# A change to a kernel

A Trainium2 kernel in raw Bass. Each change is traced through the code before it is run; then its result is given, and at the end why.

## The inputs

From the reference program:

~~~python
D_MODEL = 1024
BATCH = 1
SEQ = 256
DEPTH = 2
HY_WIDTH = 768
HY_EMB = 33
HY_FFN = 64
HY_FAST_DECAY_PCT = 0.3
HY_SLOW_DECAY_PCT = 1.5
HY_TARGET = 1e-2
HEAD_DIM = 64
ATT_GROUPS = ((128, 1), (512, 4), (2048, 16))
HEADS_PER_GROUP = 4
N_HEADS = HEADS_PER_GROUP * len(ATT_GROUPS)
ATT_WIDTH = N_HEADS * HEAD_DIM
ATT_OUT = HEADS_PER_GROUP * HEAD_DIM
ROPE_THETA = 10000.0
N_BRANCHES = 2
IN_SPLITS = (3 * HY_WIDTH, ATT_WIDTH, ATT_WIDTH, ATT_WIDTH, D_MODEL, D_MODEL)
IN_COLS = sum(IN_SPLITS)
N_EXPERTS = 16
N_GROUPS = 4
EXPERTS_PER_GROUP = N_EXPERTS // N_GROUPS
TOP_K = 2
D_EXPERT = 512
NORM_EPS = 1e-6
MASK_VALUE = -1e30
kernel_name = "hybrid_hyena_dilated_attn_grouped_moe_encoder"
_drawn_inputs = setup_inputs
def setup_inputs(seed: int = 0) -> dict:
    key = jax.random.key(seed)
    ks = iter(jax.random.split(key, 32))
    def nrm(shape, scale):
        return jax.random.normal(next(ks), shape, jnp.float32) * scale
    D, E, F = D_MODEL, N_EXPERTS, D_EXPERT
    C3 = 3 * HY_WIDTH
    return {
        "x": nrm((BATCH, SEQ, D), 1.0),
        "c": nrm((BATCH, D), 1.0),
        "norm1_g": 1.0 + nrm((DEPTH, D), 0.02),
        "norm2_g": 1.0 + nrm((DEPTH, D), 0.02),
        "w_ada": nrm((DEPTH, D, 6 * D), D ** -0.5),
        "b_ada": nrm((DEPTH, 6 * D), 0.02),
        "w_in": nrm((DEPTH, D, IN_COLS), D ** -0.5),
        "w_sc": nrm((DEPTH, 3, C3), 3 ** -0.5),
        "b_sc": nrm((DEPTH, C3), 0.02),
        "hf_w1": nrm((DEPTH, HY_EMB, HY_FFN), HY_EMB ** -0.5),
        "hf_b1": nrm((DEPTH, HY_FFN), 0.1),
        "hf_w2": nrm((DEPTH, HY_FFN, HY_FFN), HY_FFN ** -0.5),
        "hf_b2": nrm((DEPTH, HY_FFN), 0.1),
        "hf_w3": nrm((DEPTH, HY_FFN, HY_FFN), HY_FFN ** -0.5),
        "hf_b3": nrm((DEPTH, HY_FFN), 0.1),
        "hf_w4": nrm((DEPTH, HY_FFN, 2 * HY_WIDTH), 0.01),
        "hf_freq": 1.0 + nrm((DEPTH, HY_FFN), 0.01),
        "hy_bias": nrm((DEPTH, HY_WIDTH), 0.5),
        "w_br_h": nrm((DEPTH, HY_WIDTH, D), HY_WIDTH ** -0.5),
        "w_br_a": nrm((DEPTH, ATT_OUT, D), ATT_OUT ** -0.5),
        "w_out": nrm((DEPTH, D, D), D ** -0.5),
        "router_w": nrm((D, E), D ** -0.5),
        "router_bias": nrm((E,), 0.01),
        "moe_w1": nrm((DEPTH, E, D, F), D ** -0.5),
        "moe_w3": nrm((DEPTH, E, D, F), D ** -0.5),
        "moe_w2": nrm((DEPTH, E, F, D), F ** -0.5),
        "final_g": 1.0 + nrm((D,), 0.02),
    }
def setup_inputs(seed=0):
    import zlib
    import numpy as np
    out = dict(_drawn_inputs(seed))
    spreads = {}
    factors = {'hf_freq': 8.0, 'final_g': 2.796}
    for name, (base, spread) in spreads.items():
        noise = np.random.default_rng([zlib.crc32(name.encode()), seed]).standard_normal(out[name].shape)
        drawn = base * np.exp(spread * noise) if base else spread * noise
        out[name] = __import__('jax').numpy.asarray(drawn.astype(out[name].dtype))
    for name, factor in factors.items():
        out[name] = (out[name] * factor).astype(out[name].dtype)
    return out
~~~

## The kernel

This version passes the check below. Parts that the changes do not touch are left out, as marked.

~~~python
from collections import deque
from contextlib import ExitStack
import numpy as np
import concourse.bass as bass
from concourse import mybir
F32 = mybir.dt.float32
I32 = mybir.dt.int32
ALU = mybir.AluOpType
ACT = mybir.ActivationFunctionType
AX = mybir.AxisListType
P = 128
D = 1024
SEQ = 256
DEPTH = 2
NT = SEQ // P
ND = D // P
HY = 768
NH_CH = HY // P
NSC = 3 * NH_CH
EMB = 33
FFN = 64
HD = 64
HALF = HD // 2
GROUPS = 3
HPG = 4
HEADS = GROUPS * HPG
GW = HPG * HD
RADIUS = 64
DILATION = (1, 4, 16)
CLASSES = DILATION[1]
CLASS = SEQ // CLASSES
KEYS = SEQ + 2 * CLASS
UNITS = NT * HPG
NE = 16
NG = 4
EPG = NE // NG
TOP_K = 2
FE = 512
NF = FE // P
EPS = 1e-6
NEG = -1e30
FIXED = ((0, NE - 1), (1, NE - 2))
FIRST = FIXED[0]
CAP_FIRST = 64
RANKED = NE - 2 * len(FIXED)
PLAN = (((0, 3), (11, 1)), ((2, 2), (8, 1), (9, 1)), ((1, 3), (10, 1)), ((3, 2), (6, 1), (7, 1)), ((4, 2), (5, 2)))
STEPS = len(FIXED) + len(PLAN)
RANKS = [()] * len(FIXED) + [tuple(r for r, _ in step) for step in PLAN]
TILES = [(0, 0, 1, 1)] * len(FIXED) + [tuple(e for e, (_, n) in enumerate(step) for _ in range(n)) for step in PLAN]
MOE = [(s, m, e) for s in range(STEPS) for m in range(3) for e in range(max(TILES[s]) + 1)]
TURNS = 2
W = 512
HW2 = HY // 2
TAPS = SEQ + 1
FOLD = P + 1
SCALE = HD ** -0.5
N_ADA = 6 * D // W
IN_A = 9
N_EARLY = 4
N_LATE = 10
FILTER_C = 5
TAPS_STEP, SPECTRA_STEP = 3, 5
RING = 6
EXTRA = 2 * RING
TABLE, TAIL, ROWS = EXTRA + 4, EXTRA + 5, EXTRA + 6
LAST = {(0, EXTRA): 3, (0, EXTRA + 1): 3, (0, EXTRA + 2): 1, (0, EXTRA + 3): 1, (1, EXTRA + 2): 3, (1, EXTRA + 3): 3}
C_ID = 0
C_ONE = C_ID + P
C_T = C_ONE + P
C_CT = C_T + 2 * NT
C_ST = C_CT + NT * P
C_IC = C_ST + NT * P
C_NYQ = C_IC + NT * FOLD
C_IS = C_NYQ + FOLD
C_COS = C_IS + NT * FOLD
C_SIN = C_COS + SEQ
C_MASK = C_SIN + 2 * SEQ
C_TRI = C_MASK + NT * KEYS
C_IOTA = C_TRI + P
C_DESC = C_IOTA + P
C_STEP = C_DESC + NE
C_BASE = C_STEP + STEPS
C_CAP = C_BASE + NE
C_RBASE = C_CAP + NE
C_RCAP = C_RBASE + NE
C_UP = C_RCAP + NE
C_TWO = C_UP + EPG * EPG
C_ONCE = C_TWO + EPG
C_FOLD = C_ONCE + EPG
C_ALL = C_FOLD + NE
R_N1 = 0
R_WSC = R_N1 + ND
R_BSC = R_WSC + 3 * NSC
R_HYB = R_BSC + NSC
R_ALL = R_HYB + NH_CH
INV2PI = float(np.float32(1.0 / (2.0 * np.pi)))
MAGIC = 1.5 * 2.0 ** 23
N_MLP = 6
N_REST = 3
N_SMALL = 5 * DEPTH + 2
TWOPI_HI = 6.28125
TWOPI_LO = float(2.0 * np.pi - 6.28125)
PI_SAFE = 3.1415925
def constants():
# ... lines 105 to 125 left out
    tab[:, C_COS:C_COS + SEQ] = np.tile(np.cos(ang), (P // HALF, 1))
    tab[:, C_SIN:C_SIN + SEQ] = -np.tile(np.sin(ang), (P // HALF, 1))
    tab[:, C_SIN + SEQ:C_SIN + 2 * SEQ] = np.tile(np.sin(ang), (P // HALF, 1))
# ... lines 129 to 167 left out
def trunk_kernel(nc, t, out):
    with ExitStack() as ctx:
        def sb(name, shape, dt=F32):
            return ctx.enter_context(nc.sbuf_tensor(name, shape, dt))
        def sem(name):
            return ctx.enter_context(nc.semaphore(name))
# ... lines 174 to 177 left out
        hT = sb("hT", [P, ND, SEQ])
        g2b = sb("g2b", [P, D])
        LATE = 2 * 8 * W
# ... lines 181 to 183 left out
        def beside():
            a = wide[:, at[0]:at[0] + late[0]]
            at[0] += late.popleft()
            return a
# ... lines 188 to 197 left out
        KX = hy[:, 4 * HY:5 * HY]
# ... lines 199 to 217 left out
        modT = sb("modT", [P, 6 * ND])
        A1 = sb("A1", [P, ND])
# ... lines 220 to 233 left out
        AREA = 6656
# ... lines 235 to 237 left out
        def region(size):
            a = area[:, cut[0]:cut[0] + size]
            cut[0] += size
            assert cut[0] <= AREA, cut[0]
            return a
# ... lines 243 to 270 left out
        cut[0] = 0
        hg = hT[:, :, 0:P]
        sel = region(NT * P).rearrange("p (t s) -> p t s", t=NT)
        selg = [region(NT * P).rearrange("p (t s) -> p t s", t=NT) for _ in range(2)]
# ... lines 275 to 304 left out
        gscore, grank, chosen = [region(NT * NG).rearrange("p (t g) -> p t g", t=NT) for _ in range(3)]
        xT = hT[:, :, :].rearrange("p k n -> p (k n)").rearrange("p (t k s) -> p t k s", t=NT, k=ND)
        def row(i, tt):
            a = rt_at + (i * NT + tt) * NE
            return area[:, a:a + NE + 4]
        fing = g1b
        def hw4(l, b, n):
            rows = slice(l * FFN, (l + 1) * FFN)
            if l == 0:
                return taps0[rows, b * HY + n * HW2:b * HY + (n + 1) * HW2]
            if (b, n) == (1, 1):
                return hT[rows, 0:HW2 // P, P:SEQ]
            return ((rates, vec_rows), (attended,))[b][n][rows, 0:HW2]
        bank = [ctx.enter_context(nc.psum_tensor(f"bank{i}", [P, 512], F32)) for i in range(8)]
# ... lines 319 to 363 left out
        v_vec = sem("v_vec")
        v_ada = sem("v_ada")
        p_mod = sem("p_mod")
        v_mod = sem("v_mod")
        v_A1 = sem("v_A1")
        v_A2 = sem("v_A2")
        p_fil = sem("p_fil")
        v_fu = sem("v_fu")
        a_fh = sem("a_fh")
        p_kt = sem("p_kt")
        v_kt = sem("v_kt")
        p_ks = sem("p_ks")
        a_ks = sem("a_ks")
        v_kx = sem("v_kx")
        a_sq = sem("a_sq")
        v_xn = sem("v_xn")
        p_tr = sem("p_tr")
        v_hT = sem("v_hT")
        p_u = sem("p_u")
        a_u = sem("a_u")
        v_u = sem("v_u")
        v_fold = sem("v_fold")
        p_qk = sem("p_qk")
        v_qk = sem("v_qk")
        p_v = sem("p_v")
        a_v = sem("a_v")
        p_s = sem("p_s")
        v_s = sem("v_s")
        a_p = sem("a_p")
        v_p = sem("v_p")
        p_pt = sem("p_pt")
        a_pt = sem("a_pt")
        p_o = sem("p_o")
        a_yat = sem("a_yat")
        p_zt = sem("p_zt")
        a_zt = sem("a_zt")
        p_z = sem("p_z")
# ... lines 401 to 445 left out
        def spill_sems(tag):
            return {n: sem(f"{n}_{tag}") for n in (
                "x_in", "x_sel", "x_hg", "x_ahg", "x_vhg", "x_up", "x_sil", "x_act", "x_turn", "x_aturn",
                "x_down", "x_yS", "x_sc", "x_acc")}
# ... lines 450 to 467 left out
        for L in range(DEPTH):
# ... lines 469 to 472 left out
        def place_blocks():
            landings = [0] * len(halves)
            free = [(u, None) for u in range(EXTRA)]
            for key in loads:
                L, kind, b, half = key
                if kind == "moe":
# ... lines 479 to 485 left out
                    u, old = free.pop(0)
                    while (L, u) in LAST and b[0] > LAST[L, u]:
                        u, old = free.pop(0)
                    plan[key] = halves[u], u, landings[u] + 16, [old]
                    free.append((u, key))
                else:
                    at = {u: i for i, (u, _) in enumerate(free)}
                    r = min((r for r in range(RING) if 2 * r in at and 2 * r + 1 in at),
                            key=lambda r: max(at[2 * r], at[2 * r + 1]))
                    olds = [free[at[2 * r + h]][1] for h in range(2)]
# ... lines 496 to 501 left out
        def slot(L, kind, b, half=None):
            space, u, value, _ = plan[L, kind, b, half]
            return space, slot_in[u], value
        def released(L, kind, b, half):
            if kind == "ada":
                return (p_ada, b + 1) if L == 0 and b < N_EARLY else (v_ada, L * N_ADA + b + 1)
            if kind == "next":
                return v_ada, (L + 1) * N_ADA + b + 1
# ... lines 510 to 525 left out
        def acc(L, n):
            if N_EARLY <= n < N_LATE:
                return acc_main[n % 2]
            return (acc_next if L or n >= N_LATE else acc_start)[n % 2]
        def rate_bank(l, n):
            return filter_bank(l, n) if l else bank[1 + n]
        def spectra_after(L, c):
            u = 2 * (c - FILTER_C)
            return range(u, u + 2) if L == 0 and c >= FILTER_C and u < 8 else ()
        def taps_after(L, c):
            return range(4 + 2 * c, 6 + 2 * c) if L == 0 and c < 2 else ()
        def nyquist_after(L, c):
            return L == 0 and c == FILTER_C + 4
        def taps_in(L, s, spot):
            return range(4 * spot, 4 * spot + 4) if L + 1 < DEPTH and s == TAPS_STEP else ()
        def spectra_in(L, s, spot):
            return range(4 * spot, 4 * spot + 4) if L + 1 < DEPTH and s == SPECTRA_STEP else ()
        def nyquist_in(L, s):
            return L + 1 < DEPTH and s == SPECTRA_STEP + 1
        def filter_bank(L, n):
            return bank[(5, 4 if L else 7)[n]]
# ... lines 547 to 550 left out
        def settle(eng):
            eng.sem_inc(s_settled, 1)
        block = ctx.enter_context(nc.Block())
        @block.sync
        def _(sp):
# ... lines 556 to 561 left out
            for L, kind, b, half in loads:
# ... lines 563 to 585 left out
                elif kind == "moe":
                    s, m, e = b
                    if (m, e, half) == (0, 0, 0) and s >= len(FIXED):
                        if s == len(FIXED):
                            sp.wait_ge(v_order, L + 1)
# ... lines 591 to 610 left out
        def _(pool):
# ... lines 612 to 625 left out
            for L in range(DEPTH):
# ... lines 627 to 642 left out
                for j in range(4):
                    half = slice(64 * (j % 2), 64 * (j % 2) + 64)
                    pool.dma_start(modT[half, (3 + j // 2) * ND:(4 + j // 2) * ND],
                                   mod_rows[32 * j:32 * j + 1, :].rearrange("a (p k) -> a p k", k=ND)).then_inc(s_gbias, 16)
                if L + 1 < DEPTH:
# ... lines 648 to 660 left out
        def _(pe):
            def mm(dst, lhsT, rhs, start, stop):
                return pe.matmul(dst, lhsT, rhs, start=start, stop=stop, skip_group_check=True)
            def keep_clock(b, n):
                for _ in range(n):
                    mm(bank[b][:, 0:2 * P], ident, cst[:, C_ID:C_ID + 2 * P], True, True)
            def keep_clock_short(b, n):
                for _ in range(n):
                    mm(bank[b][:, 0:P], ident, ident, True, True)
            for L in range(DEPTH):
                def landed(kind, b):
                    w, landing, value = slot(L, kind, b)
                    pe.wait_ge(landing, value)
                    return w
                def block_of(kind, b):
                    return landed(kind, b)[:, :].rearrange("p (k f) -> p k f", f=W)
# ... lines 677 to 690 left out
                        for j in range(4):
                            last = mm(bank[0 if l else 6][:, n * 4 + j:n * 4 + j + 1], part[:, j * P:(j + 1) * P],
                                      ones[:, 0:1], True, True)
                        last.then_inc(p_mod, 1)
                def ada(n):
                    w = block_of("ada", n)
                    if n >= 1:
                        pe.wait_ge(v_ada, n)
                    for h in range(2):
                        for j in range(4):
                            k = h * 4 + j
                            last = mm(bank[4][32 * j:32 * j + 32, :], cpad[:, k, :], w[:, k, :], h == 0, h == 1)
                    last.then_inc(p_ada, 1)
                def transposes_to_h():
                    pe.wait_ge(v_xn, L + 1)
                    pe.wait_ge(a_xn1, L + 1)
                    for k in range(ND):
                        for tt in range(NT):
                            last = pe.transpose(bank[k // 2][:, (k % 2) * SEQ + tt * P:(k % 2) * SEQ + (tt + 1) * P],
                                                xn[:, tt, k * P:(k + 1) * P], ident)
                        if k % 2:
                            last.then_inc(p_tr, 1)
                def rates_to_all(l):
                    if l == 0:
                        pe.wait_ge(s_rates, 16 * 2)
                    for n in range(2):
                        last = mm(rate_bank(l, n)[:, 0:HW2], ones[32 * n:32 * n + 1, :], rates[32 * n:32 * n + 1, :],
                                  True, True)
                    last.then_inc(p_fil, 1)
                def taps(u, l):
                    if u == 0:
                        pe.wait_ge(a_fh, 3)
                        pe.wait_ge(s_taps, (1, 5)[l] * 16)
                        pe.wait_ge(a_dec, 8 * l + (1, 8)[l])
                    b, lt, n = u // (2 * NT), u // 2 % NT, u % 2
                    if u >= 2:
                        pe.wait_ge(v_kt, l * 12 + u - 1)
# ... lines 728 to 732 left out
                def spectrum(u, l):
                    b, m, n = u // 4, u // 2 % 2, u % 2
                    if u < 2:
                        pe.wait_ge(v_kt, (l + 1) * 12)
                        pe.wait_ge(s_tab, 16)
                    else:
                        pe.wait_ge(a_ks, l * 8 + u - 1)
                    mm(filter_bank(l, n)[:, 0:HW2], (ctab, stab)[b][:, m, :],
                       decays[l][:, b, (m + b) % 2, n * HW2:(n + 1) * HW2], True, True).then_inc(p_ks, 1)
                if L == 0:
# ... lines 743 to 745 left out
                    mm(bank[7][:, 0:TAPS], hw1[:, :, :].rearrange("k l n -> k (l n)"), zpos[0:EMB, :], True, True)\
                        .then_inc(p_fil, 1)
                    keep_clock(3, 3)
                    pe.wait_ge(s_c, 16)
                    pe.transpose(bank[0][:, 0:ND], crow, ident[0:ND, 0:ND]).then_inc(p_c, 1)
                    pe.wait_ge(s_mlp23, 16 * 2)
                    for s, w in ((1, hw2), (2, hw3)):
# ... lines 753 to 757 left out
                        last.then_inc(p_fil, 1)
                        keep_clock(3, 4)
                    rates_to_all(0)
                    pe.wait_ge(v_c, 2)
# ... lines 762 to 764 left out
                    taps(1, 0)
                    keep_clock_short(3, 7)
                    ada(1)
                    taps(2, 0)
                    taps(3, 0)
                    pe.wait_ge(s_small, 16 * N_SMALL)
                    for l in range(DEPTH):
                        pe.transpose(bank[6][:, l * P:l * P + R_ALL], vrows[l][:, :], ident[0:R_ALL, 0:R_ALL])
                    pe.transpose(bank[6][:, DEPTH * P:DEPTH * P + DEPTH * 6 * ND], brow[:, :],
                                 ident[0:DEPTH * 6 * ND, 0:DEPTH * 6 * ND]).then_inc(p_vec, 1)
                    keep_clock(3, 4)
                    ada(2)
                    pe.wait_ge(v_vec, 4)
                    ada_post(0)
                    ada_post(1)
                    transposes_to_h()
                    ada_post(2)
                    keep_clock(7, 4)
                    ada(3)
                    keep_clock_short(7, 3)
                    ada_post(3)
                    keep_clock(7, 2)
                    keep_clock_short(7, 2)
                else:
                    keep_clock(6, 12)
                    keep_clock_short(6, 2)
                    transposes_to_h()
                for c in range(NSC):
                    w = block_of("in", c // 4)
                    if c >= 4:
                        pe.wait_ge(v_u, L * NSC + c - 3)
                    for k in range(ND):
                        if c == 0 and k % 2 == 0:
                            pe.wait_ge(v_hT, L * 4 + k // 2 + 1)
                        last = mm(bank[c % 4][:, 0:SEQ], w[:, k, (c % 4) * P:(c % 4 + 1) * P], hT[:, k, :],
                                  k == 0, k == ND - 1)
                    last.then_inc(p_u, 1)
                    for u in taps_after(L, c):
                        taps(u, L)
                    for u in spectra_after(L, c):
                        spectrum(u, L)
                    if c in (9, 13, 16):
                        ada_post(4 + (c - 8) // 4)
                def project(g):
                    col = NSC * P + g * GW
                    b, o = col // W, col % W
                    w = block_of("in", b)
                    if g >= 2:
                        pe.wait_ge(v_qk, L * 6 + g - 1)
                    for xx in range(2):
                        for k in range(ND):
                            for hh in range(HPG):
                                a = o + hh * HD + xx * HALF
                                last = mm(bank[4 + g % 2][hh * HALF:(hh + 1) * HALF, xx * SEQ:(xx + 1) * SEQ],
                                          w[:, k, a:a + HALF], hT[:, k, :], k == 0, k == ND - 1)
                    last.then_inc(p_qk, 1)
                def conv_turn():
                    pe.wait_ge(v_kx, (L + 1) * 2)
                    pe.wait_ge(v_fold, (L + 1) * NH_CH)
                    for tt in range(NT):
                        for half in range(2):
                            for j in range(3):
                                c = half * 3 + j
                                last = pe.transpose(bank[tt * 2 + half][:, j * P:(j + 1) * P],
                                                    folded[:, c, tt, :], ident)
                            last.then_inc(p_zt, 1)
                def conv_spectrum(u):
                    m, n = u // 2, u % 2
                    if u == 0:
                        pe.wait_ge(a_zt, (L + 1) * 4)
                    if u >= 2:
                        pe.wait_ge(v_z, L * 4 + u - 1)
                    for s, tab in enumerate((ctab, stab)):
                        last = mm(bank[2 * (u % 2) + s][:, 0:HW2], tab[:, m, :],
                                  ztok[:, (m + s) % 2, n * HW2:(n + 1) * HW2], True, True)
                    last.then_inc(p_z, 1)
                def conv_back(c):
                    if c == 0:
                        pe.wait_ge(v_z, (L + 1) * 4)
                    if c >= 4:
                        pe.wait_ge(v_y, L * NH_CH + c - 3)
                    part = slice(c * P, (c + 1) * P)
                    even, odd = bank[c % 4][:, 0:FOLD], bank[c % 4][:, FOLD:2 * FOLD]
                    mm(bank[c % 4][:, 0:2 * FOLD], Ks[:, 0, part], istab_both, True, False)
                    mm(even, Kr[:, 0, part], ictab[:, 0, :], False, False)
                    mm(even, Ks[:, 1, part], istab[:, 1, :], False, True)
                    last = mm(odd, Kr[:, 1, part], ictab[:, 1, :], False, True)
                    last.then_inc(p_y, 1)
# ... lines 853 to 873 left out
                def near_values():
                    w = block_of("in", 7)
                    for tt in range(NT):
                        for k in range(ND):
                            last = mm(bank[6][:, tt * GW:(tt + 1) * GW], hT[:, k, tt * P:(tt + 1) * P], w[:, k, GW:W],
                                      k == 0, k == ND - 1)
                    last.then_inc(p_v, 1)
                def class_values(pair):
                    w = block_of("in", 8)
                    for r in range(2 * pair, 2 * pair + 2):
                        for k in range(ND):
                            for g in range(2):
                                last = mm(bank[(7, 4)[pair]][g * CLASS:(g + 1) * CLASS, r % 2 * GW:(r % 2 + 1) * GW],
                                          hT[:, k, :].rearrange("p (j r) -> p r j", r=CLASSES)[:, r, :],
                                          w[:, k, g * GW:(g + 1) * GW], k == 0, k == ND - 1)
                    last.then_inc(p_v, 1)
# ... lines 890 to 907 left out
                def turn_prob(u):
                    pe.wait_ge(v_p, L * UNITS + u + 1)
                    if u:
                        pe.wait_ge(a_pt, L * UNITS + u)
                    for b in range(KEYS // P):
                        last = pe.transpose(bank[5][:, b * P:(b + 1) * P], prob[:, u, b * P:(b + 1) * P], ident)
                    last.then_inc(p_pt, 1)
                def values(u):
                    tt, hh = u // HPG, u % HPG
                    pe.wait_ge(a_pt, L * UNITS + u + 1)
                    rows, cols = slice(hh % 2 * HD, hh % 2 * HD + HD), slice(hh * HD, (hh + 1) * HD)
                    o = hh // 2 * SEQ + tt * P
                    for kt in range(NT):
                        mm(bank[6][rows, o:o + P], v0[:, kt, cols], pT[:, kt * P:(kt + 1) * P], kt == 0, False)
                    for c in range(2):
                        last = mm(bank[6][rows, o + c * CLASS:o + (c + 1) * CLASS], v12[:, 2 * tt + c, cols],
                                  pT[:, SEQ + c * CLASS:SEQ + (c + 1) * CLASS], False, True)
                    last.then_inc(p_o, 1)
                def gate(q, tt, half):
                    w = block_of("in", IN_A + q)
                    if q >= 1 and half == 0:
                        pe.wait_ge(a_gate, L * 8 + 2 * q + tt - 1)
                    for k in range(4 * half, 4 * half + 4):
                        last = mm(bank[(7, 4)[tt]][:, :], hT[:, k, tt * P:(tt + 1) * P], w[:, k, :],
                                  k == 0, k == ND - 1)
                    if half:
                        last.then_inc(p_gate, 1)
# ... lines 935 to 954 left out
                def branch(q, w, src, ks, o):
                    for tt in range(NT):
                        if q >= 1:
                            pe.wait_ge(v_br, L * 8 + 2 * q + tt - 1)
                        for k in range(ks):
                            last = mm(bank[2 + tt][:, :], src[:, k, tt * P:(tt + 1) * P], w[:, k, o:o + W],
                                      k == 0, k == ks - 1)
                        last.then_inc(p_br, 1)
# ... lines 963 to 985 left out
                if L + 1 < DEPTH:
                    pe.wait_ge(v_A1, L + 2)
                def turn_x(tt):
                    pe.wait_ge(v_wo, L * 4 + NT + tt + 1)
                    columns = x[:, tt, :].rearrange("p (m k) -> p k m", k=ND)
                    for k in range(ND):
                        last = pe.transpose(bank[4 + 2 * tt + k // 4][:, (k % 4) * P:(k % 4 + 1) * P],
                                            columns[:, k, :], ident)
                        if k % 4 == 3:
                            last.then_inc(p_tr, 1)
                def route(tt):
                    for r in range(2):
                        if r == 0:
                            pe.wait_ge(v_ra, L + 1)
                            pe.wait_ge(v_xT, L * NT + tt + 1)
                        else:
                            pe.wait_ge(a_xT, L * NT + tt + 1)
                        for j in range(4):
                            k = 4 * r + j
                            last = mm(bank[tt][32 * j:32 * j + 32, 0:P], routerA[:, k, :], xT[:, tt, k, :],
                                      r == 0, r == 1)
                    last.then_inc(p_part, 1)
# ... lines 1008 to 1034 left out
                def gather(s):
                    pe.wait_ge(v_sel, L * STEPS + s + 1)
                    if s >= 2:
                        pe.wait_ge(v_acc, (L * STEPS + s - 2) * 4 + 2)
                    for k in range(ND):
                        for tt in range(NT):
                            last = mm(bank[2 + k // 4][:, (k % 4) * P:(k % 4 + 1) * P], xn[:, tt, k * P:(k + 1) * P],
                                      sel[:, tt, :], tt == 0, tt == NT - 1)
                        if k % 4 == 3:
                            last.then_inc(p_hg, 1)
# ... lines 1045 to 1063 left out
                def turn(s):
                    n = L * STEPS + s
                    pe.wait_ge(v_act, n + 1)
                    for f in range(NF):
                        last = pe.transpose(bank[0][:, f * P:(f + 1) * P], act[:, f::NF], ident)
                    last.then_inc(p_actT, 1)
                    for tt in range(NT):
                        last = pe.transpose(bank[1][:, tt * P:(tt + 1) * P], selg[s % 2][:, tt, :], ident)
                    last.then_inc(p_selT, 1)
# ... lines 1073 to 1091 left out
                def scatter(s):
# ... lines 1093 to 1095 left out
                    for tt in range(NT):
                        for h in range(2):
# ... lines 1098 to 1103 left out
                            if L + 1 < DEPTH and k == 2 and s + 1 in (TAPS_STEP, TAPS_STEP + 1):
                                pe.wait_ge(v_kt, (L + 1) * 12 + 4 * (s + 2 - TAPS_STEP))
                            if L + 1 < DEPTH and k == 2 and s + 1 in (SPECTRA_STEP, SPECTRA_STEP + 1):
                                pe.wait_ge(a_ks, (L + 1) * 8 + 4 * (s + 2 - SPECTRA_STEP))
                            k += 1
                            mm(bank[2 + 2 * tt + h][:, :], selT[:, tt * P:(tt + 1) * P],
                               yS[:, h * W:(h + 1) * W], True, True).then_inc(p_sc, 1)
                def next_filter(s, spot):
                    if L + 1 < DEPTH and (s, spot) == (TAPS_STEP - 1, 0):
                        pe.wait_ge(v_acc, (L * STEPS + s - 1) * 4)
                        rates_to_all(L + 1)
                    if taps_in(L, s, spot) or spectra_in(L, s, spot):
                        pe.wait_ge(v_acc, (L * STEPS + s - 1 + spot) * 4)
                    for u in taps_in(L, s, spot):
                        taps(u, L + 1)
                    for u in spectra_in(L, s, spot):
                        spectrum(u, L + 1)
                keep_clock_short(7, 2)
                pe.wait_ge(a_xn, L + 1)
                gather(0)
# ... lines 1124 to 1142 left out
                with pe.If(over > 0):
                    X = spill[L]
# ... lines 1145 to 1187 left out
        def _(sc):
# ... lines 1189 to 1197 left out
            for L in range(DEPTH):
                vT = vTs[L]
                def squares():
                    for tt in range(NT):
                        last = sc.activation(xn[:, tt, :], x[:, tt, :], ACT.Square, scale=D ** -0.5,
                                             accum_out=ss[:, tt:tt + 1])
                    last.then_inc(a_chain, 1)
                    sc.wait_ge(a_chain, L * 4 + 1)
                    sc.activation(rs[:, :], ss[:, :], ACT.Sqrt, bias=eps[:, :]).then_inc(a_sq, 1)
                def spectrum_kept(u, l):
                    b, m, n = u // 4, u // 2 % 2, u % 2
                    sc.wait_ge(p_ks, l * 8 + u + 1)
                    sc.activation((Kr, Ks)[b][:, m, n * HW2:(n + 1) * HW2], filter_bank(l, n)[:, 0:HW2], ACT.Copy)\
                      .then_inc(a_ks, 1)
                def decay(l):
                    sc.wait_ge(p_fil, 4 + l)
                    for b in range(2):
                        for lt in range(NT):
                            for n in range(2):
                                at = C_T + b * NT + lt
                                sc.activation(decays[l][:, b, lt, n * HW2:(n + 1) * HW2], rate_bank(l, n)[:, 0:HW2], ACT.Exp,
                                              scale=cst[:, at:at + 1]).then_inc(a_dec, 1)
                sc.wait_ge(v_layer, L + 1)
                if L == 0:
                    for s in range(3):
                        sc.wait_ge(v_fu, s + 1)
                        sc.activation(fh[:, :], fu, ACT.Sin).then_inc(a_fh, 1)
                    decay(0)
                    sc.wait_ge(s_x, 16 * NT)
                    squares()
                else:
                    sc.wait_ge(v_ss, L)
                    sc.activation(rs[:, :], ss[:, :], ACT.Sqrt, bias=eps[:, :]).then_inc(a_sq, 1)
                sc.wait_ge(v_rs, L + 1)
                sc.activation(xn[:, 1, :], x[:, 1, :], ACT.Copy, scale=rs[:, 1:2]).then_inc(a_xn1, 1)
                for c in range(NSC):
                    sc.wait_ge(p_u, L * NSC + c + 1)
                    if c >= 2 * NH_CH + 1:
                        sc.wait_ge(v_u, L * NSC + c)
                    dst = x0T[:, c, :] if c < NH_CH else zvT[:, c - NH_CH, :] if c < 2 * NH_CH else tmp[:, 0:SEQ]
                    sc.activation(dst, bank[c % 4][:, 0:SEQ], ACT.Identity,
                                  bias=vT[:, R_BSC + c:R_BSC + c + 1],
                                  scale=vT[:, R_WSC + NSC + c:R_WSC + NSC + c + 1]).then_inc(a_u, 1)
                    for u in spectra_after(L, c):
                        spectrum_kept(u, L)
                for tt in range(NT):
                    for half in range(2):
                        sc.wait_ge(p_zt, L * 4 + 2 * tt + half + 1)
                        sc.activation(ztok[:, tt, half * HW2:(half + 1) * HW2],
                                      bank[tt * 2 + half][:, 0:HW2], ACT.Copy).then_inc(a_zt, 1)
                def weigh(tt):
                    sc.wait_ge(v_s, L * NT + tt + 1)
                    for u in range(tt * HPG, (tt + 1) * HPG):
                        last = sc.activation(prob[:, u, :], prob[:, u, :], ACT.Exp, bias=stat[:, 2, u:u + 1],
                                             scale=SCALE, accum_out=stat[:, 1, u:u + 1])
                    last.then_inc(a_p, 1)
                def keep_values(n, dst, src):
                    sc.wait_ge(p_v, L * 3 + n + 1)
                    sc.activation(dst.rearrange("p a n -> p (a n)"), src[:, :], ACT.Copy).then_inc(a_v, 1)
                def open_gate(q, tt):
                    if q >= 2:
                        sc.wait_ge(v_br, L * 8 + 2 * (q - 2) + tt + 1)
                    sc.wait_ge(p_gate, L * 8 + 2 * q + tt + 1)
                    sc.activation(sg[:, q % 2, tt, :], bank[(7, 4)[tt]][:, :], ACT.Sigmoid).then_inc(a_gate, 1)
# ... lines 1262 to 1287 left out
                def square_part(n, tt):
                    sc.wait_ge(v_wo, L * 4 + 2 * n + tt + 1)
                    return sc.activation(merged[:, tt, n * W:(n + 1) * W], x[:, tt, n * W:(n + 1) * W], ACT.Square,
                                         scale=D ** -0.5, accum_out=ssq[:, n, tt:tt + 1])
                def root(tt):
                    sc.wait_ge(a_chain, L * 4 + 3 + tt)
                    return sc.activation(rs[:, tt:tt + 1], ssq[:, 1, tt:tt + 1], ACT.Sqrt, bias=sse[:, tt:tt + 1])
                def keep_xT(tt):
                    sc.wait_ge(p_tr, L * 8 + 4 + 2 * tt + 2)
                    sc.activation(xT[:, tt, 4:ND, :].rearrange("p k s -> p (k s)"), bank[5 + 2 * tt][:, :], ACT.Copy)\
                      .then_inc(a_xT, 1)
                def keep_part(tt):
                    sc.wait_ge(p_part, L * NT + tt + 1)
                    sc.activation(part[:, tt, :], bank[tt][:, 0:P], ACT.Copy).then_inc(a_part, 1)
# ... lines 1302 to 1314 left out
                for tt in range(NT):
                    last = sc.activation(xn[:, tt, :].rearrange("p (k m) -> p k m", k=ND),
                                         x[:, tt, :].rearrange("p (m k) -> p k m", k=ND), ACT.Copy,
                                         scale=rs[:, tt:tt + 1])
                last.then_inc(a_xn, 1)
                def rows_to_h():
                    for k in range(4):
                        last = sc.activation(hg[:, k, :], bank[2][:, k * P:(k + 1) * P], ACT.Identity,
                                             bias=modT[:, 3 * ND + k:3 * ND + k + 1], scale=A2[:, k:k + 1])
                    return last
                sc.wait_ge(p_hg, L * STEPS * 2 + 1)
                rows_to_h().then_inc(a_hg, 1)
                for s in range(STEPS):
                    n = L * STEPS + s
                    sc.wait_ge(p_up, n * 2 + 1)
                    sc.activation(sil, bank[0][:, :], ACT.Silu).then_inc(a_sil, 1)
                    if L + 1 < DEPTH and s == TAPS_STEP - 1:
                        decay(L + 1)
                    for u in spectra_in(L, s, 0):
# ... lines 1334 to 1347 left out
                with sc.If(over > 0):
                    X = spill[L]
# ... lines 1350 to 1358 left out
                            def rows_in(name, part):
                                return t[name][L, e, :, :].rearrange("(p k) f -> p k f", p=P)[:, part * half_k:(part + 1) * half_k, :]
                            def columns_in(part):
                                return t["moe_w2"][L, e, :, :].rearrange("(p k) f -> p k f", p=P)[:, part * half_f:(part + 1) * half_f, :]
# ... lines 1363 to 1382 left out
                sc.activation(stat[:, 10, 0:1], eps[:, :], ACT.Sqrt)
                used = ((sil, actT[:, :, :].rearrange("p f s -> p (f s)")), (hT[:, 0:4, P:SEQ], hT[:, 4:ND, P:SEQ]))
                for tt in range(NT):
                    for h in range(2):
                        sc.wait_ge(v_acc, ((L + 1) * STEPS - 1) * 4 + 2 * tt + h + 1)
                        last = sc.activation(used[tt][h], x[:, tt, h * W:(h + 1) * W], ACT.Square, scale=D ** -0.5,
                                             accum_out=ssq[:, h, tt:tt + 1])
                last.then_inc(a_chain, 1)
            sc.wait_ge(v_ss, DEPTH)
            sc.activation(rs[:, :], ss[:, :], ACT.Sqrt, bias=eps[:, :]).then_inc(a_sq, 1)
            sc.wait_ge(v_fin, 1)
            sc.wait_ge(v_rs, DEPTH + 1)
            sc.activation(xn[:, 0, 0:W], x[:, 0, 0:W], ACT.Copy, scale=rs[:, 0:1]).then_inc(a_chain, 1)
            for n, (tt, h) in enumerate(((0, 1), (1, 1))):
                sc.wait_ge(v_fin, 2 * n + 2)
# ... lines 1398 to 1400 left out
        def _(dv):
# ... lines 1402 to 1404 left out
            def halved(link):
                link(dv.tensor_scalar(sse[:, :], ss[:, :], EPS, -0.5, ALU.add, ALU.mult))
            def rsqrt(link):
                link(dv.reciprocal(rs[:, :], rs[:, :]))
                link(dv.tensor_tensor(sse[:, :], sse[:, :], rs[:, :], ALU.mult))
                link(dv.tensor_tensor(sse[:, :], sse[:, :], rs[:, :], ALU.mult))
                link(dv.scalar_tensor_tensor(rs[:, :], sse[:, :], 1.5, rs[:, :], ALU.add, ALU.mult))
            def link(ins):
                count[0] += 1
                ins.then_inc(v_chain, 1)
                dv.wait_ge(v_chain, count[0])
            for L in range(DEPTH):
                vT = vTs[L]
                def ada_copy(n):
                    dv.wait_ge(p_ada, n + 1)
                    if n >= 2:
                        dv.wait_ge(p_mod, n - 1)
                    dv.tensor_copy(acc(L, n), bank[4][:, :]).then_inc(v_ada, 1)
                def ada_part(n, k, l=L, kind="ada"):
# ... lines 1424 to 1426 left out
                    if k == 0:
                        dv.wait_ge(landing, value)
                        if n >= 2 or kind == "next":
                            dv.wait_ge(p_mod, l * N_ADA + n - 1)
                        link(dv.tensor_scalar(part, wk, c, None, ALU.mult))
# ... lines 1432 to 1435 left out
                def ada_parts(first, start, stop):
                    for i in range(start, stop):
                        ada_part(first + i // ND, i % ND)
                def ada_gate(n):
                    if n // 2 in (2, 5):
                        g = g1b if n // 2 == 2 else g2b
                        cols = slice((n % 2) * W, (n % 2 + 1) * W)
                        dv.wait_ge(s_gbias, L * 96 + 32)
                        dv.wait_ge(p_mod, L * N_ADA + n + 1)
                        dv.tensor_tensor(g[:, cols], bank[7 if n < N_LATE else 1][:, :], g[:, cols], ALU.add).then_inc(v_mod, 1)
                def norm():
                    if L:
                        dv.wait_ge(a_chain, L * 4 + 1)
                        dv.tensor_tensor(ss[:, :], ssq[:, 0, :], ssq[:, 1, :], ALU.add).then_inc(v_ss, 1)
                        dv.wait_ge(v_ss, L)
                    else:
                        dv.wait_ge(a_sq, 1)
                    halved(link)
                    dv.wait_ge(a_sq, L * 2 + 1)
                    rsqrt(link)
                    dv.sem_inc(v_rs, 1)
                    return dv.tensor_scalar(xn[:, 0, :], x[:, 0, :], rs[:, 0:1], None, ALU.mult)
                def to_h():
                    for j in range(4):
                        dv.wait_ge(p_tr, L * 8 + j + 1)
                        for k in (2 * j, 2 * j + 1):
                            last = dv.tensor_scalar(hT[:, k, :], bank[j][:, (k % 2) * SEQ:(k % 2 + 1) * SEQ],
                                                    A1[:, k:k + 1], modT[:, k:k + 1], ALU.mult, ALU.add)
                        last.then_inc(v_hT, 1)
                def angle(s):
                    dv.wait_ge(p_fil, s + 1)
                    if s:
                        dv.wait_ge(a_fh, s)
                    link(dv.tensor_scalar(fu, bank[7][:, 0:TAPS], hvT[:, s:s + 1], hvT[:, 3:4], ALU.add, ALU.mult))
                    link(dv.tensor_scalar(fk, fu, INV2PI, MAGIC, ALU.mult, ALU.add))
                    link(dv.tensor_scalar(fk, fk, MAGIC, None, ALU.subtract))
                    link(dv.scalar_tensor_tensor(fu, fk, -TWOPI_HI, fu, ALU.mult, ALU.add))
                    link(dv.scalar_tensor_tensor(fu, fk, -TWOPI_LO, fu, ALU.mult, ALU.add))
                    dv.tensor_scalar(fu, fu, PI_SAFE, -PI_SAFE, ALU.min, ALU.max).then_inc(v_fu, 1)
                def shift_and_scale(l):
                    dv.wait_ge(p_mod, l * N_ADA + N_EARLY)
                    cols = slice(0, 2 * ND)
                    link(dv.tensor_tensor(modT[:, cols], bank[0 if l else 6][:, cols], bT[:, l, cols], ALU.add))
                    dv.scalar_tensor_tensor(A1[:, :], modT[:, ND:2 * ND], 1.0, vTs[l][:, R_N1:R_N1 + ND],
                                            ALU.add, ALU.mult).then_inc(v_A1, 1)
                    dv.wait_ge(v_A1, l + 1)
                def decayed(u, l):
                    b, lt, n = u // (2 * NT), u // 2 % NT, u % 2
                    dv.wait_ge(a_dec, 8 * l + u + 1)
                    dv.wait_ge(p_kt, l * 8 + u + 1)
                    taps = decays[l][:, b, lt, n * HW2:(n + 1) * HW2]
                    dv.tensor_tensor(taps, filter_bank(l, n)[:, 0:HW2], taps, ALU.mult).then_inc(v_kt, 1)
                def butterfly(l, half):
                    d = decays[l]
                    a, b = ((d[:, 0, :, :], d[:, 1, :, :]), (d[:, :, 0, :], d[:, :, 1, :]))[half]
                    dv.wait_ge(v_kt, l * 12 + 8 + 2 * half)
                    dv.tensor_tensor(a, a, b, ALU.add).then_inc(v_kt, 1)
                    dv.wait_ge(v_kt, l * 12 + 9 + 2 * half)
                    dv.scalar_tensor_tensor(b, b, -2.0, a, ALU.mult, ALU.add).then_inc(v_kt, 1)
                def nyquist_row(l):
                    dv.wait_ge(a_ks, (l + 1) * 8)
                    link(dv.tensor_copy(KX[:, :], Kr[:, 0, :]))
                    dv.tensor_copy(KX[0:1, :], Ks[0:1, 0, :]).then_inc(v_kx, 1)
                    dv.wait_ge(v_kx, l * 2 + 1)
                    dv.memset(Ks[0:1, 0, :], 0.0).then_inc(v_kx, 1)
# ... lines 1501 to 1531 left out
                for c in range(NSC):
# ... lines 1533 to 1550 left out
                    for u in taps_after(L, c):
                        decayed(u, L)
                    if L == 0 and c in (2, 3):
                        butterfly(0, c - 2)
                    if c and nyquist_after(L, c - 1):
                        nyquist_row(L)
                    if c >= 2:
# ... lines 1558 to 1560 left out
                def keep_rows():
                    dv.wait_ge(p_mod, L * N_ADA + 10)
                    dv.wait_ge(v_z, (L + 1) * 4)
                    dv.tensor_copy(mod_rows, bank[6][:, :]).then_inc(v_sh, 1)
                def second_shift_and_scale():
                    dv.wait_ge(s_gbias, L * 96 + 96)
                    cols = slice(3 * ND, 5 * ND)
                    link(dv.tensor_tensor(modT[:, cols], modT[:, cols], b2[:, L, :, :].rearrange("p a k -> p (a k)"),
                                          ALU.add))
                    dv.scalar_tensor_tensor(A2[:, :], modT[:, 4 * ND:5 * ND], 1.0, n2[:, L, :],
                                            ALU.add, ALU.mult).then_inc(v_A2, 1)
                    dv.wait_ge(v_A2, L + 1)
                    link(dv.tensor_tensor(shifted, router[:, :, :],
                                          modT[:, 3 * ND:4 * ND].unsqueeze(2).to_broadcast([P, ND, NE]), ALU.mult))
                    dv.tensor_reduce(shift_sum, shifted.rearrange("p k e -> p e k"), AX.X, ALU.add).then_inc(v_sh, 1)
                def rope(g):
# ... lines 1577 to 1610 left out
                def conv_out(c):
                    dv.wait_ge(p_y, L * NH_CH + c + 1)
                    even, odd = bank[c % 4][:, 0:FOLD], bank[c % 4][:, FOLD:2 * FOLD]
                    near, far, hyb = zvT[:, c, 0:P], zvT[:, c, P:SEQ], vT[:, R_HYB + c:R_HYB + c + 1]
                    dv.scalar_tensor_tensor(near, near, hyb, even[:, 1:FOLD], ALU.mult, ALU.add)
                    link(dv.scalar_tensor_tensor(far, far, hyb, even[:, P - 1::-1], ALU.mult, ALU.add))
                    dv.tensor_tensor(near, near, odd[:, 1:FOLD], ALU.add)
                    link(dv.tensor_tensor(far, far, odd[:, P - 1::-1], ALU.subtract))
                    dv.tensor_tensor(x0T[:, c, :], x0T[:, c, :], zvT[:, c, :], ALU.mult).then_inc(v_y, 1)
# ... lines 1620 to 1663 left out
                def next_sums(first, stop):
                    for n in range(first, stop if L + 1 < DEPTH else first):
                        for k in range(ND):
                            ada_part(n, k, L + 1, "next")
# ... lines 1668 to 1692 left out
                def add_to_x(n, tt):
                    dv.wait_ge(p_wo, L * 4 + 2 * n + tt + 1)
                    cols = slice(n * W, (n + 1) * W)
                    link(dv.tensor_tensor(mtmp, bank[2 * n + tt][:, :], g1b[:, cols], ALU.mult))
                    dv.tensor_tensor(x[:, tt, cols], x[:, tt, cols], mtmp, ALU.add).then_inc(v_wo, 1)
                    dv.wait_ge(v_wo, L * 4 + 2 * n + tt + 1)
                def keep_xT(tt):
                    dv.wait_ge(p_tr, L * 8 + 4 + 2 * tt + 1)
                    dv.tensor_copy(xT[:, tt, 0:4, :].rearrange("p k s -> p (k s)"), bank[4 + 2 * tt][:, :])\
                      .then_inc(v_xT, 1)
# ... lines 1703 to 1722 left out
                def per_group(r):
                    return r.rearrange("p (a e) -> p a e", e=EPG)
# ... lines 1725 to 1754 left out
                def first_two(r):
                    return rb[r][:, :, FIRST[0]:FIRST[1] + 1:FIRST[1] - FIRST[0]].unsqueeze(3)\
                        .to_broadcast([P, NT, 2, CAP_FIRST])
                def halves(a):
                    return a.rearrange("p t (j s) -> p t j s", j=2)
# ... lines 1760 to 1763 left out
                def select(s):
                    b = s % 2
                    for tt in range(NT):
                        dv.tensor_scalar(selg[b][:, tt, :], iota, where[:, s, tt:tt + 1], token[:, 2, tt:tt + 1],
                                         ALU.is_equal, ALU.mult)
                        last = dv.tensor_scalar(selh[:, tt, :], iota, where[:, s, NT + tt:NT + tt + 1],
                                                token[:, 3, tt:tt + 1], ALU.is_equal, ALU.mult)
                    link(last)
                    link(dv.tensor_tensor(selg[b], selg[b], selh, ALU.add))
                    dv.tensor_scalar(sel, selg[b], 0.0, None, ALU.is_gt).then_inc(v_sel, 1)
                def rows_to_h():
                    for k in range(4, ND):
                        last = dv.tensor_scalar(hg[:, k, :], bank[3][:, (k - 4) * P:(k - 3) * P], A2[:, k:k + 1],
                                                modT[:, 3 * ND + k:3 * ND + k + 1], ALU.mult, ALU.add)
                    return last
                def accumulate(s):
                    n = L * STEPS + s
                    k = 0
                    for tt in range(NT):
                        for h in range(2):
                            cols = slice(h * W, (h + 1) * W)
                            dv.wait_ge(p_sc, n * 4 + k + 1)
                            if n:
                                dv.wait_ge(v_acc, (n - 1) * 4 + k + 1)
                            k += 1
                            dv.tensor_tensor(x[:, tt, cols], x[:, tt, cols], bank[2 + 2 * tt + h][:, :], ALU.add)\
                              .then_inc(v_acc, 1)
# ... lines 1791 to 1799 left out
                def inner(a):
                    return a.unsqueeze(2).to_broadcast([P, NE, NE])
                def outer(a):
                    return a.unsqueeze(1).to_broadcast([P, NE, NE])
                def both(a):
                    return a.unsqueeze(1).to_broadcast([P, NT, NE])
# ... lines 1806 to 1865 left out
                with dv.If(over > 0):
                    X = spill[L]
# ... lines 1868 to 1905 left out
            L = DEPTH
# ... lines 1907 to 1919 left out
_INS = ["x", "c", "norm1_g", "norm2_g", "w_ada", "b_ada", "w_in", "w_sc", "b_sc", "hf_w1", "hf_b1", "hf_w2", "hf_b2",
        "hf_w3", "hf_b3", "hf_w4", "hf_freq", "hy_bias", "w_br_h", "w_br_a", "w_out", "router_w", "router_bias",
        "moe_w1", "moe_w3", "moe_w2", "final_g"]
def kernel(**inputs):
# ... lines 1924 to 1927 left out
    for name in _INS:
        a = np.ascontiguousarray(inputs[name])
        arrays[f"in_{name}_dram"] = a
        t[name] = nc.dram_tensor(f"in_{name}_dram", a.shape, mybir.dt.from_np(a.dtype), kind="ExternalInput").ap()
    for name, a in zip(("cst", "decay", "zpos"), constants()):
        arrays[f"in_{name}_dram"] = a
        t[name] = nc.dram_tensor(f"in_{name}_dram", a.shape, F32, kind="ExternalInput").ap()
    out = nc.dram_tensor("out_0_dram", (1, SEQ, D), F32, kind="ExternalOutput").ap()
# ... lines 1936 to 1939 left out
~~~

## The check

Each version is built for the chip and then run in the instruction-level simulator with its race detector on. The run must end, and the outputs must be finite and agree with the reference within bounds. A version can fail by a data race, a semaphore race, a deadlock, NaN or inf, wrong values, a read of memory that it has not written, or a refusal by the build. The simulator fills memory that was never written with NaN and refuses most reads of bytes that still belong to an earlier tile. The race detector takes semaphore waits and drains, with what follows from them, as order. Queue order serves between TensorE's matmuls and transposes, except in the row-tile case below; on another engine it does not order a compute instruction's write after an earlier compute instruction's read, whatever the distance. It also counts as data races, when nothing orders them, two engines on one PSUM bank and 32-partition quadrant, reads included; two matmuls from different row tiles of one tiling mode into one bank and quadrant; and two Pool instructions in which different Q7 cores both read or both write the same 16 partitions, the cores being counted from each operand's start partition. A wait on an engine's compute instruction covers its earlier compute instructions. Most reads of SBUF or PSUM bytes last written under another tensor's name are refused, padding included.

## Change 1, to the kernel above

~~~diff
--- before.py
+++ after.py
@@ -379,6 +379,7 @@
         v_xn = sem("v_xn")
         p_tr = sem("p_tr")
         v_hT = sem("v_hT")
+        a_hT = sem("a_hT")
         p_u = sem("p_u")
         a_u = sem("a_u")
         v_u = sem("v_u")
@@ -786,16 +787,16 @@
                     keep_clock(7, 2)
                     keep_clock_short(7, 2)
                 else:
-                    keep_clock(6, 12)
-                    keep_clock_short(6, 2)
+                    keep_clock(6, 8)
+                    keep_clock_short(6, 3)
                     transposes_to_h()
                 for c in range(NSC):
                     w = block_of("in", c // 4)
                     if c >= 4:
                         pe.wait_ge(v_u, L * NSC + c - 3)
                     for k in range(ND):
-                        if c == 0 and k % 2 == 0:
-                            pe.wait_ge(v_hT, L * 4 + k // 2 + 1)
+                        if c == 0:
+                            pe.wait_ge((v_hT, a_hT)[k % 2], L * 4 + k // 2 + 1)
                         last = mm(bank[c % 4][:, 0:SEQ], w[:, k, (c % 4) * P:(c % 4 + 1) * P], hT[:, k, :],
                                   k == 0, k == ND - 1)
                     last.then_inc(p_u, 1)
@@ -1230,6 +1231,12 @@
                     sc.activation(rs[:, :], ss[:, :], ACT.Sqrt, bias=eps[:, :]).then_inc(a_sq, 1)
                 sc.wait_ge(v_rs, L + 1)
                 sc.activation(xn[:, 1, :], x[:, 1, :], ACT.Copy, scale=rs[:, 1:2]).then_inc(a_xn1, 1)
+                sc.wait_ge(v_A1, L + 1)
+                for j in range(4):
+                    sc.wait_ge(p_tr, L * 8 + j + 1)
+                    k = 2 * j + 1
+                    sc.activation(hT[:, k, :], bank[j][:, SEQ:2 * SEQ], ACT.Identity, bias=modT[:, k:k + 1],
+                                  scale=A1[:, k:k + 1]).then_inc(a_hT, 1)
                 for c in range(NSC):
                     sc.wait_ge(p_u, L * NSC + c + 1)
                     if c >= 2 * NH_CH + 1:
@@ -1458,10 +1465,8 @@
                 def to_h():
                     for j in range(4):
                         dv.wait_ge(p_tr, L * 8 + j + 1)
-                        for k in (2 * j, 2 * j + 1):
-                            last = dv.tensor_scalar(hT[:, k, :], bank[j][:, (k % 2) * SEQ:(k % 2 + 1) * SEQ],
-                                                    A1[:, k:k + 1], modT[:, k:k + 1], ALU.mult, ALU.add)
-                        last.then_inc(v_hT, 1)
+                        dv.tensor_scalar(hT[:, 2 * j, :], bank[j][:, 0:SEQ], A1[:, 2 * j:2 * j + 1],
+                                         modT[:, 2 * j:2 * j + 1], ALU.mult, ALU.add).then_inc(v_hT, 1)
                 def angle(s):
                     dv.wait_ge(p_fil, s + 1)
                     if s:
~~~

### Trace

1. The diff, hunk by hunk.
- Hunk 1 adds semaphore `a_hT`.
- Hunk 2 (PE): at L = 1, `keep_clock(6, 12)` becomes `keep_clock(6, 8)` and the short form goes from 2 to 3. At c = 0, PE now waits before every k: on `v_hT` for even k, on `a_hT` for odd k, both to `L * 4 + k // 2 + 1`.
- Hunk 3 (ACT) adds a wait on `v_A1`, then four activations over `bank[j][:, SEQ:2 * SEQ]` into `hT[:, 2j+1, :]`, each with a wait on `p_tr` and an increment of `a_hT`.
- Hunk 4 (DVE): `to_h` keeps only even k, reading `bank[j][:, 0:SEQ]`, with `v_hT` incremented per j.

2. Semaphore `a_hT`: is it counted consistently? ACT increments it four times per layer. At L = 0, k = 1, 3, 5, 7 wait for 1, 2, 3, 4. At L = 1 they wait for 5, 6, 7, 8. `v_hT` also rises four times a layer, and k = 0, 2, 4, 6 wait for L*4 + 1..4. One engine increments each, so the counts agree. The total number of semaphores cannot be formed from the printed lines; one is added.

3. The keep_clock calls write `bank[6]` only, with the same operand shapes as before. Only their number changes at L = 1. The short form writes 128 of the 256 columns in the same bank. No wait goes away with them, so this place closes.

4. Can the new ACT waits deadlock? ACT stands at `sc.wait_ge(v_A1, L + 1)` after incrementing `a_xn1`, which PE needs for `transposes_to_h`. At L = 0, `v_A1` comes from `shift_and_scale(0)`, which waits for `p_mod` 4. PE reaches that through `ada_post(3)`, whose predecessors need `v_ada`, `v_vec`, `v_xn`, `a_xn1`, `a_fh` and `a_dec`. ACT has issued its share of these already (three Sins, `decay(0)`, the xn1 copy). ACT's next duty is the `p_u` loop, which PE starts only after hT. The body of `ada_post` is partly left out, but the printed waits show no cycle. At L = 1, PE's `v_A1 >= L + 2` wait during layer 0 shows the value 2 is given early.

5. Operands of the activation: is each legal and written? The input is fp32 PSUM [128, 256] within one 2 KiB bank (bytes 1024 to 2047), and ScalarE may read PSUM. The bias `modT[:, k:k+1]` and scale `A1[:, k:k+1]` are [128, 1] in SBUF. `modT` columns 0:16 are written by the linked DVE add before the `v_A1` increment, and A1 by the incrementing instruction itself, so the wait covers both. The function scale*in + bias equals the former A1*x + mod. Column k = 7 for j = 3 lies inside both. The values agree.

6. WAR on hT by ACT: are earlier readers of hT finished? At L = 1, `p_tr >= 8 + j + 1` is incremented by a PE transpose, and a wait on it covers PE's earlier reads, including `hg` and `xT`. ACT's own scratch Square into `hT[:, 4:ND, P:SEQ]` is followed by `a_chain`, DVE's wait on it in `norm`, `v_ss`, and ACT's `sc.wait_ge(v_ss, L)`. That order closes through DVE.

7. Which banks does each engine touch after a given `p_tr`? PE puts k = 2j into columns 0:256 of `bank[j]` and k = 2j+1 into columns 256:512 of the same bank, then increments `p_tr` once. For j = 0 at L = 0 both readers wait for `p_tr` 1:
- DVE: `dv.tensor_scalar(hT[:, 0, :], bank[0][:, 0:SEQ], ...)`.
- ACT: `sc.activation(hT[:, 1, :], bank[0][:, SEQ:2 * SEQ], ...)`.
Both span 128 partitions, hence all four quadrants of bank 0. The destinations in hT are disjoint, so only the bank matters.

8. Does something order the two reads? ACT's waits before its read are `v_rs` L+1, `v_A1` L+1 and `p_tr` j+1. `v_rs` and `v_A1` come from DVE instructions other than the `to_h` reads; only `v_hT` marks those, and ACT never waits on it. In the other direction, DVE's `to_h` waits only on `p_tr`, never on `a_hT`. For j = 1 (`p_tr` 2, bank 1), a middle trip, nothing is added. For j = 3 at L = 1 (`p_tr` 12, bank 3) it is the same pair again. The Trainium skill's PSUM page states that a ScalarE read against a VectorE read in one bank and quadrant raises `PSUM_COLLISION`, disjoint columns included. The check counts reads as well. The suspicion stands on every j and in both layers.

9. A second place: PE's first matmul at c = 0. Before, the `v_hT` wait for k = 0 came after both reads of bank 0. Now k = 0 waits only for `v_hT` L*4+1, and `mm(bank[0][:, 0:SEQ], ..., True, False)` writes bank 0. ACT's read of `bank[0][:, 256:512]` is covered only by the `a_hT` wait for k = 1, which stands after that write is issued. So a TensorE write and a ScalarE read of bank 0 are unordered, another conflict of the same kind. For c = 1, 2, 3 (banks 1 to 3), PE has passed all `a_hT` waits of c = 0, so those close.

10. hT data for PE: k odd is awaited by `a_hT` at c = 0, and all later uses follow on the PE queue. Later ACT work on hT (`keep_xT`, `rows_to_h`) lies behind `p_tr` and `p_hg`, after PE's reads. This place closes.

11. Weighing: counts, values and progress hold. The split by column halves leaves both engines reading the same bank after the same `p_tr` value with no edge between them, on every schedule that the detector judges by waits. The PE write of step 9 is second. Met first is the ACT against DVE read of bank 0 at L = 0. The forecast is a data race in the form of a PSUM bank conflict.

Verdict before the run: it fails with a data race (chance of passing: 3 in 100).

### Result

The version failed with a data race.

~~~text
PsumBankConflict: PSUM bank conflict (core 0): DVE READ(bank0) and the earlier Activation READ(bank0) both use PSUM bank 0, partitions 0-31, and nothing orders them: the earlier instruction is Activation instruction #24 and engine DVE is only synchronized with Activation instructions through #23.
Prior Instruction I-5974 : ACT Activation wait:S[p_tr]>=1 out=[dt.float32@hT_set+256:[[2048, 128], [1, 256]]] in=[dt.float32@bank0_set+256:[[512, 128], [1, 256]], dt.float32@modT_set+1:[[48, 128], [1, 1]], dt.float32@A1_set+1:[[8, 128], [1, 1]], 0] func=ActivationFunctionType.Identity  update:S[a_hT]++1
Current Instruction I-6850 : DVE TensorScalarPtr wait:S[p_tr]>=1 out=[dt.float32@hT_set:[[2048, 128], [1, 256]]] in=[dt.float32@bank0_set:[[512, 128], [1, 256]], dt.float32@A1_set:[[8, 128], [1, 1]], dt.float32@modT_set:[[48, 128], [1, 1]]] op0=AluOpType.mult reverse0=False op1=AluOpType.add reverse1=False apply_transpose=False is_tensor_scalar_addr=False is_scalar_tensor_tensor=False is_tensor_tensor_scan=False negate_second_output=False  update:S[v_hT]++1
~~~

## Trying a fix

Steps 7 and 8 found it: Activation instruction #24, `I-5974`, and DVE's `I-6850` both read `bank0` behind `p_tr` 1, while DVE is synchronized only through #23. A repair can give each bank one reader, and it has to cover step 9's `mm` write; splitting by bank, with PE's waits remapped, does both, unserialized.

~~~diff
--- before.py
+++ after.py
@@ -796,6 +796,6 @@
                         pe.wait_ge(v_u, L * NSC + c - 3)
                     for k in range(ND):
-                        if c == 0:
-                            pe.wait_ge((v_hT, a_hT)[k % 2], L * 4 + k // 2 + 1)
+                        if c == 0 and k % 2 == 0:
+                            pe.wait_ge((v_hT, a_hT)[k // 2 % 2], L * 4 + 2 * (k // 4) + 2)
                         last = mm(bank[c % 4][:, 0:SEQ], w[:, k, (c % 4) * P:(c % 4 + 1) * P], hT[:, k, :],
                                   k == 0, k == ND - 1)
@@ -1233,9 +1233,9 @@
                 sc.activation(xn[:, 1, :], x[:, 1, :], ACT.Copy, scale=rs[:, 1:2]).then_inc(a_xn1, 1)
                 sc.wait_ge(v_A1, L + 1)
-                for j in range(4):
+                for j in (1, 3):
                     sc.wait_ge(p_tr, L * 8 + j + 1)
-                    k = 2 * j + 1
-                    sc.activation(hT[:, k, :], bank[j][:, SEQ:2 * SEQ], ACT.Identity, bias=modT[:, k:k + 1],
-                                  scale=A1[:, k:k + 1]).then_inc(a_hT, 1)
+                    for k in (2 * j, 2 * j + 1):
+                        sc.activation(hT[:, k, :], bank[j][:, (k % 2) * SEQ:(k % 2 + 1) * SEQ], ACT.Identity,
+                                      bias=modT[:, k:k + 1], scale=A1[:, k:k + 1]).then_inc(a_hT, 1)
                 for c in range(NSC):
                     sc.wait_ge(p_u, L * NSC + c + 1)
@@ -1464,8 +1464,9 @@
                     return dv.tensor_scalar(xn[:, 0, :], x[:, 0, :], rs[:, 0:1], None, ALU.mult)
                 def to_h():
-                    for j in range(4):
+                    for j in (0, 2):
                         dv.wait_ge(p_tr, L * 8 + j + 1)
-                        dv.tensor_scalar(hT[:, 2 * j, :], bank[j][:, 0:SEQ], A1[:, 2 * j:2 * j + 1],
-                                         modT[:, 2 * j:2 * j + 1], ALU.mult, ALU.add).then_inc(v_hT, 1)
+                        for k in (2 * j, 2 * j + 1):
+                            dv.tensor_scalar(hT[:, k, :], bank[j][:, (k % 2) * SEQ:(k % 2 + 1) * SEQ],
+                                             A1[:, k:k + 1], modT[:, k:k + 1], ALU.mult, ALU.add).then_inc(v_hT, 1)
                 def angle(s):
                     dv.wait_ge(p_fil, s + 1)
~~~

DVE alone reads banks 0 and 2, ACT alone banks 1 and 3. PE waits for `v_hT` 2, `a_hT` 2, `v_hT` 4 and `a_hT` 4, plus `L * 4`, so both reads of bank 0 precede its first matmul. Each semaphore still rises four times per layer. The remaining risk is a fault hidden so far: a left-out use of `hT`, `A1` or `modT` ordered only against DVE. The printed chains through PE make that unlikely. Chance of passing: 85 in 100.

The patched version passed the check.

The run confirms that one reader per bank, with PE waiting for both reads of a pair, passes the check; it was not run on a chip. The patch cures the fault and keeps the change's sharing between ACT and DVE. It gives up the overlap of a bank's two halves, and PE waits per pair again, as before the change. The bank split and the remapped waits were tested only together. One reader per bank was not the only possible repair, since a semaphore wait between the two reads of a bank would order them too. The bank split alone does not cover step 9's write; the wait of k = 0 for `v_hT` at `L * 4 + 2` does.

## Why change 1 failed

The rule is in the check's text and on the Trainium skill's PSUM page: two engines may not use one bank and quadrant together, reads and disjoint columns included. Before the change, DVE read both halves alone, and PE's wait on `v_hT` came after both.

A chip would be harmed when the reads overlap in time: the skill page reports `PSUM_COLLISION` and mostly wrong data for such readers (not run here).

The trace in hindsight. The forecast was right, by the real cause. Steps 7 and 8 decided it, and they hold. Step 4 rested partly on the left-out `ada_post`; the error was raised at layer 0 before the run could end, so freedom from deadlock in the failing version was not shown. Step 9's second fault, PE's first c = 0 matmul into bank 0 against ACT's read, was not reported. The patched version lacks it in both layers: DVE alone reads bank 0 there, and k = 0 waits for `v_hT` at `L * 4 + 2`, after both reads.

To carry over. When PSUM evacuation is split between ScalarE and VectorE, check that the split follows banks or quadrants and not column halves, or that a wait orders the two engines' accesses, and that the next matmul into each bank and quadrant is ordered after every engine's reads there.
